# Two transformer blocks with convolution, sparse and linear attention, cross-attention and FFN

A Trainium2 kernel in Tile, and a series of changes to it. Each change is traced through the code, then its result is given.

The kernel runs two transformer blocks on 256 tokens; activations and weights are split into high and low F32R parts so that products keep nearly fp32 precision. Long products accumulate on PE in the two `acc` tiles of `pacc`, short ones in the four `ps` tiles of `pps`, and the vector and scalar engines move the sums to SBUF. Attention-like work is written as Python generators held in the list `chains`: `tick()`, called after each weight piece in `cm_pair` and `tm_part`, advances each of them by one `yield`, and `finish()` runs them to the end. The semaphores are derived from the order in which accesses are issued, so a reader waits only for writes issued ahead of it. Tiles of one tag share that tag's `bufs` slots, and a slot is free again once all accesses to its tile are done.

## The inputs

The reference program's inputs, by name, type and shape:

~~~text
x: float32 [1, 256, 2048]
w_in: float32 [1, 2048, 18688]
pool_w: float32 [1, 4, 256, 256]
pool_scale: float32 [1, 1024]
sgu_ln_g: float32 [1, 1024]
sgu_ln_b: float32 [1, 1024]
sgu_w: float32 [1, 8, 128, 128]
sgu_b: float32 [1, 8, 128]
attn_sinks: float32 [1, 16]
rel_bias: float32 [32, 16]
conv_w: float32 [1, 31, 1024]
conv_b: float32 [1, 1024]
conv_ln_g: float32 [1, 1024]
conv_ln_b: float32 [1, 1024]
w_branch: float32 [1, 4, 1024, 2048]
w_out: float32 [1, 2048, 2048]
ln_g: float32 [1, 2048]
ln_b: float32 [1, 2048]
mem_2: float32 [1, 256, 2048]
g_mix_2: float32 [1, 2048]
w_in_2: float32 [1, 2048, 5672]
b_nsa_gate_2: float32 [1, 24]
g_q_2: float32 [1, 128]
g_kc_2: float32 [1, 128]
g_ks_2: float32 [1, 128]
g_kw_2: float32 [1, 128]
pe_k_2: float32 [1, 32, 128]
pe_v_2: float32 [1, 32, 128]
w_ck1_2: float32 [1, 4096, 256]
w_ck2_2: float32 [1, 256, 128]
w_cv1_2: float32 [1, 4096, 256]
w_cv2_2: float32 [1, 256, 128]
g_nsa_out_2: float32 [1, 128]
w_gk2_2: float32 [1, 16, 512]
b_gk_2: float32 [1, 512]
g_gla_out_2: float32 [1, 256]
w_out_2: float32 [1, 2048, 2048]
g_cross_2: float32 [1, 2048]
g_mem_2: float32 [1, 2048]
w_cq_2: float32 [1, 2048, 512]
w_ck_2: float32 [1, 2048, 512]
w_cv_2: float32 [1, 2048, 512]
g_cq_2: float32 [1, 128]
g_ck_2: float32 [1, 128]
w_co_2: float32 [1, 512, 2048]
g_ffn_2: float32 [1, 2048]
w_gu_2: float32 [1, 2048, 11264]
w_down_2: float32 [1, 5632, 2048]
~~~

## The kernel

This version passes the check below. Parts that the changes do not touch are left out, as marked.

~~~python
import math
import itertools
from contextlib import ExitStack
import concourse.bass as bass
import concourse.tile as tile
from concourse import mybir
from concourse.masks import make_identity
from concourse._compat import with_exitstack
F32 = mybir.dt.float32
F32R = mybir.dt.float32r
BF16 = mybir.dt.bfloat16
AF = mybir.ActivationFunctionType
ALU = mybir.AluOpType
AX = mybir.AxisListType
PSUM = bass.MemoryType.PSUM
P = 128
T = 256
D = 2048
W = 1024
DFF = 5632
NFF = DFF // P
CONV_K = 31
ALPHA = 2 ** 0.25
LN_EPS = 1e-5
EPS = 1e-6
NCMP = 15
TM = 552
@with_exitstack
def tile_two_blocks(ctx: ExitStack, tc: tile.TileContext, a: dict, out, parts=(1, 2)):
    nc = tc.nc
    V, S, PE, G = nc.vector, nc.scalar, nc.tensor, nc.gpsimd
    cst = ctx.enter_context(tc.tile_pool(name="cst", bufs=1))
    st = ctx.enter_context(tc.tile_pool(name="st", bufs=3))
    ev = ctx.enter_context(tc.tile_pool(name="ev", bufs=4))
    sm = ctx.enter_context(tc.tile_pool(name="sm", bufs=4))
    pacc = ctx.enter_context(tc.tile_pool(name="pacc", bufs=2, space=PSUM))
    pps = ctx.enter_context(tc.tile_pool(name="pps", bufs=4, space=PSUM))
    ident = cst.tile([P, P], F32, name="ident")
    make_identity(nc, ident)
    ones = cst.tile([P, P], F32, name="ones")
    V.memset(ones, 1.0)
    eps = cst.tile([P, 3], F32, name="eps")
# ... lines 43 to 45 left out
    def hi(offset=5000):
        return tc.high_priority(offset=offset)
    chains = []
    def chain(g):
        if next(g, chains) is not chains:
            chains.append(g)
        return g
    def tick():
        for g in list(chains):
            if next(g, chains) is chains:
                chains.remove(g)
    def finish(*gs):
        for g in gs or list(chains):
            for _ in g:
                pass
            if g in chains:
                chains.remove(g)
    def load_half(src, n=1024, cuts=1):
        wf = st.tile([P, 1024], F32, name="wf", bufs=4)
        wh = st.tile([P, 1024], F32R, name="wh")
        wl = st.tile([P, 1024], F32R, name="wl")
# ... lines 67 to 73 left out
    def load_w(src):
        return [load_half(src[:, 0:1024]), load_half(src[:, 1024:2048])]
    def split(dst, src):
        S.copy(dst[:, :, 0:T], src)
        V.tensor_sub(dst[:, :, T:2 * T], src, dst[:, :, 0:T].bitcast(F32))
    def new_acc():
        return pacc.tile([P, 2, 512], F32, name="acc")
    def ps_tile():
        return pps.tile([P, 512], F32, name="ps")
    def cm_block(acc, e, w, nk, x, k0=0, first=True, last=True):
        wh, wl, o = w
        for k in range(nk):
# ... lines 86 to 90 left out
            else:
                PE.matmul(acc[:, e, 0:T], lhsT=wl[:, lhs], rhs=x(k0 + k)[:, 0:T], start=False, stop=False)
                PE.matmul(acc[:, e, :], lhsT=wh[:, lhs], rhs=x(k0 + k), start=begin, stop=True)
    def cm_pair(srcs, x, pre=None):
        acc = new_acc()
        for i in range(2):
            for e, src in enumerate(srcs):
                wh, wl = pre if pre is not None and (i, e) == (0, 0) else load_half(src[:, 1024 * i:1024 * (i + 1)])
                cm_block(acc, e, (wh, wl, 0), 8, x, k0=8 * i, first=i == 0, last=i == 1)
                tick()
        return acc
    def cm_sum(dst, acc, n=2):
        lo = ev.tile([P, 2, T], F32, name="lo", bufs=2)
        with hi():
            S.copy(lo[:, :n, :], acc[:, :n, T:2 * T])
            return V.tensor_add(dst, acc[:, :n, 0:T], lo[:, :n, :])
    def tm_part(acc, src, g0, g1, nk, n, x):
        for g in range(g0, g1):
            wh, wl = load_half(src(g // 2)[:, (g % 2) * 2 * n:(g % 2 + 1) * 2 * n], 2 * n)
            for kk in range(2):
                k = g * 2 + kk
                cols = slice(kk * n, (kk + 1) * n)
                for h in range(2):
                    xh = x(k)[:, h * P:(h + 1) * P]
                    xl = x(k)[:, T + h * P:T + (h + 1) * P]
                    PE.matmul(acc[:, h, :n], lhsT=xh, rhs=wh[:, cols], start=k == 0, stop=False)
                    PE.matmul(acc[:, h, :n], lhsT=xh, rhs=wl[:, cols], start=False, stop=False)
                    PE.matmul(acc[:, h, :n], lhsT=xl, rhs=wh[:, cols], start=False, stop=k == nk - 1)
            tick()
    def tm_chunk(src, nk, n, x):
        acc = new_acc()
        tm_part(acc, src, 0, nk // 2, nk, n, x)
        return acc
    def rsqrt(dst, src, bias, scale):
        S.activation(dst, src, AF.Sqrt, bias=bias, scale=scale)
        V.reciprocal(dst, dst)
    def bc(ap, n):
        return ap.unsqueeze(2).to_broadcast([ap.shape[0], ap.shape[1], n])
    def bc_mid(ap, n):
        return ap.unsqueeze(1).to_broadcast([ap.shape[0], n, ap.shape[1]])
    act = ctx.enter_context(tc.tile_pool(name="act", bufs=2))
    rbp = ctx.enter_context(tc.tile_pool(name="rbp", bufs=1))
    x16 = ctx.enter_context(tc.tile_pool(name="x16", bufs=1))
    mkv = ctx.enter_context(tc.tile_pool(name="mkv", bufs=1))
    yact_ctx = ExitStack()
    ctx.enter_context(yact_ctx)
    yact = yact_ctx.enter_context(tc.tile_pool(name="yact", bufs=2))
    def act_pair(pool, name):
        t = [pool.tile([P, 8, 512], F32R, name=name) for _ in range(2)]
        return t, (lambda k: t[k // 8][:, k % 8, :])
    def row_bc(pool, name, src, n, **kw):
        t = pool.tile([P, n], F32, name=name, **kw)
        nc.sync.dma_start(t, src.partition_broadcast(P))
        return t
    def block1():
        with ExitStack() as c1:
            sd = c1.enter_context(tc.tile_pool(name="sd", bufs=3))
            s8 = c1.enter_context(tc.tile_pool(name="s8", bufs=4))
            def s8t():
                return s8.tile([P, 8, T], F32, name="s8")
            pv = mkv.tile([P, 280], F32, name="cv")
            xt, x = act_pair(act, "xa")
            pre = None
            for q in range(8):
                xs = ev.tile([P, 2, T], F32, name="ev")
# ... lines 156 to 163 left out
            def sec(col, j, pre=None):
                b = col // P + 2 * j
                return cm_pair([a["win"][b], a["win"][b + 1]], x, pre)
            def silu_sec(col, pre=None, after=None):
                g = s8t()
                for j in range(4):
                    acc = sec(col, j, pre if j == 0 else None)
                    sl = slice(2 * j, 2 * j + 2)
                    cm_sum(g[:, sl, :], acc)
                    sg = ev.tile([P, 2, T], F32, name="ev")
                    S.activation(sg, g[:, sl, :], AF.Sigmoid)
                    last = V.tensor_mul(g[:, sl, :], g[:, sl, :], sg)
                    if after is not None:
                        after(last, j)
                return g
            def yt():
                t = yact.tile([P, 8, 512], F32R, name="ya")
                return t, (lambda k: t[:, k, :])
            ga = silu_sec(1024, pre)
            mixt, mixx = yt()
            with tc.tile_pool(name="poolp", bufs=1) as pp:
                inv = row_bc(pp, "inv", a["inv"], 64).rearrange("p (g t) -> p g t", g=4)
                for hf in range(2):
                    ap = pp.tile([P, 4, 272], F32, name="ap", bufs=2)
# ... lines 188 to 191 left out
                    b0 = pp.tile([P, 4, 272], F32, name="b0")
                    b1 = pp.tile([P, 4, 272], F32, name="b1")
# ... lines 194 to 202 left out
                    for o, s in got:
                        gi = 2 * hf + o // 2
                        m = ev.tile([P, 2, T], F32, name="ev")
# ... lines 206 to 210 left out
            lnr = s8.tile([P, 2, W], F32, name="s8")
            nc.sync.dma_start(lnr[:, 0, :], a["sgu_ln_g"].partition_broadcast(P))
            nc.sync.dma_start(lnr[:, 1, :], a["sgu_ln_b"].partition_broadcast(P))
            sw = s8.tile([P, 2, 8, P], F32, name="s8")
# ... lines 215 to 218 left out
            v = s8.tile([P, 2, W], F32, name="s8")
            vv = mkv.tile([P, 2, P], F32, name="ck")
# ... lines 221 to 228 left out
            for h in range(2):
                bs = sm.tile([P, 2, 6], F32, name="bs")
                mv = sm.tile([P, 2], F32, name="mv")
                for i in range(2):
                    V.bn_stats(bs[:, i, :], v[:, h, i * 512:(i + 1) * 512])
                V.bn_aggr(mv, bs)
                rsqrt(mv[:, 1:2], mv[:, 1:2], eps[:, 0:1], 1.0)
                V.tensor_scalar(v[:, h, :], v[:, h, :], mv[:, 0:1], mv[:, 1:2], op0=ALU.subtract, op1=ALU.mult)
                V.tensor_mul(v[:, h, :], v[:, h, :], lnr[:, 0, :])
                V.tensor_add(v[:, h, :], v[:, h, :], lnr[:, 1, :])
            ug = silu_sec(4096)
            yat, ya = yt()
            pw = load_w(a["poolw"])
            for g in range(4):
# ... lines 243 to 246 left out
                t = ev.tile([P, 2, T], F32, name="ev")
# ... lines 248 to 251 left out
            for j in range(4):
                acc = sec(2048, j)
                t = ev.tile([P, 2, T], F32, name="ev")
# ... lines 255 to 257 left out
            for j in range(4):
# ... lines 259 to 265 left out
                sp = ev.tile([P, 2, T], F32, name="ev")
                V.tensor_add(sp.rearrange("p e (n t) -> p e n t", n=2), psv.rearrange("p e (n t) -> p e n t", n=2),
                             sw[:, 1, 2 * j:2 * j + 2, :].unsqueeze(2).to_broadcast([P, 2, 2, P]))
                V.tensor_mul(sp, sp, ug[:, 2 * j:2 * j + 2, :])
                split(ybt[:, 2 * j:2 * j + 2, :], sp)
            c2 = ExitStack()
            c1.enter_context(c2)
            cp = c2.enter_context(tc.tile_pool(name="cp", bufs=1))
            glu = cp.tile([P, 8, 286], F32, name="glu")
            V.memset(glu[:, :, 0:30], 0.0)
            cy = s8t()
            for j in range(4):
                sg = ev.tile([P, 2, T], F32, name="ev")
                cm_sum(sg, sec(8448, j))
                S.activation(sg, sg, AF.Sigmoid)
                t = ev.tile([P, 2, T], F32, name="ev")
                cm_sum(t, sec(7424, j))
                V.tensor_mul(glu[:, 2 * j:2 * j + 2, 30:], t, sg)
            taps = iter([(c, k) for c in range(8) for k in range(CONV_K)])
            def conv(last, n):
                with tc.issue_after(last.ins):
                    for c, k in itertools.islice(taps, n):
                        y, w = cy[:, c, :], cw[:, c, k:k + 1]
                        if k == 0:
                            V.tensor_scalar(y, glu[:, c, 0:T], w, cb[:, c:c + 1], op0=ALU.mult, op1=ALU.add)
                        else:
                            V.scalar_tensor_tensor(y, glu[:, c, k:k + T], w, y, op0=ALU.mult, op1=ALU.add)
            gd = silu_sec(9472, after=lambda last, j: conv(last, 8))
            merged = x16.tile([P, 16, T], F32, name="x16")
            def merge(i, y, first=False, after=None):
                for j in range(8):
                    g = ev.tile([P, 2, T], F32, name="ev")
                    cm_sum(g, sec(10496 + i * D, j))
                    S.activation(g, g, AF.Sigmoid)
                    acc = new_acc()
                    for e, (wh, wl) in enumerate(load_w(a["wbr"][i, j])):
                        cm_block(acc, e, (wh, wl, 0), 8, y)
                    p = ev.tile([P, 2, T], F32, name="ev")
                    cm_sum(p, acc)
                    m = merged[:, 2 * j:2 * j + 2, :]
                    if first:
                        last = V.tensor_mul(m, g, p)
                    else:
                        V.tensor_mul(p, p, g)
                        last = V.tensor_add(m, m, p)
                    if after is not None:
                        after(last, j)
            merge(0, ya, first=True, after=lambda last, j: conv(last, 14))
            ap_ = c2.enter_context(tc.tile_pool(name="ap", bufs=2))
            kT = ev.tile([P, T], F32, name="ev")
            kd = ap_.tile([P, 2, T], F32, name="kd", bufs=1)
            sink = row_bc(ap_, "sink", a["sinks"], 16, bufs=1)
            acc = cm_pair([a["win"][6144 // P]], x)
            cm_sum(kT.unsqueeze(1), acc, n=1)
            V.tensor_copy(kd[0:64, 0, :], kT[0:64, :])
            V.tensor_copy(kd[64:128, 1, :], kT[64:128, :])
            nc.sync.dma_start(kd[64:128, 0, :], kT[0:64, :])
            nc.sync.dma_start(kd[0:64, 1, :], kT[64:128, :])
            qT = s8t()
            for j in range(4):
                conv(cm_sum(qT[:, 2 * j:2 * j + 2, :], sec(5120, j)), 10)
            gc = silu_sec(6400, after=lambda last, j: conv(last, 10))
            yct, yc = yt()
            def weights(b):
                kv = b // 4
                bt = ap_.tile([P, 2, T], F32, name="bt")
                nc.sync.dma_start(bt, a["bias"][:, 2 * b:2 * b + 2, :])
                G.affine_select(out=bt, in_=bt, pattern=[[0, 2], [-1, T]], compare_op=ALU.is_ge, fill=-1e30,
                                base=P, channel_multiplier=1)
                G.affine_select(out=bt, in_=bt, pattern=[[0, 2], [1, T]], compare_op=ALU.is_ge, fill=-1e30,
                                base=-1, channel_multiplier=-1)
                pr = ap_.tile([P, 2, 384], F32, name="pr")
                for hh in range(2):
                    rows = slice(64 * hh, 64 * hh + 64)
                    ps = ps_tile()
                    PE.matmul(ps[:, 0:P], lhsT=qT[rows, b, 0:P], rhs=kd[rows, kv, 0:P], start=True, stop=True)
                    PE.matmul(ps[:, P:384], lhsT=qT[rows, b, P:T], rhs=kd[rows, kv, :], start=True, stop=True)
                    V.scalar_tensor_tensor(pr[:, hh, 0:P], ps[:, 0:P], 0.125, bt[:, hh, P:T], op0=ALU.mult, op1=ALU.add)
                    V.scalar_tensor_tensor(pr[:, hh, P:384], ps[:, P:384], 0.125, bt[:, hh, :], op0=ALU.mult, op1=ALU.add)
                stt = sm.tile([P, 4, 4], F32, name="stt")
                m, l, es = stt[:, 0, :], stt[:, 1, :], stt[:, 2, :]
                m2 = m.rearrange("p (h n) -> p h n", h=2)
                sk = bc(sink[:, 2 * b:2 * b + 2], 2)
                V.tensor_reduce(m2[:, :, 0:1], pr[:, :, 0:P], axis=AX.X, op=ALU.max)
                V.tensor_reduce(m2[:, :, 1:2], pr[:, :, P:384], axis=AX.X, op=ALU.max)
                V.tensor_tensor(m2, m2, sk, op=ALU.max)
                V.tensor_sub(es.rearrange("p (h n) -> p h n", h=2), sk, m2)
                V.tensor_scalar_mul(m, m, -1.0)
                S.activation(es, es, AF.Exp)
                for hh in range(2):
                    for n, sl in enumerate((slice(0, P), slice(P, 384))):
                        i = 2 * hh + n
                        S.activation(pr[:, hh, sl], pr[:, hh, sl], AF.Exp, bias=m[:, i:i + 1], accum_out=l[:, i:i + 1])
                V.tensor_add(l, l, es)
                V.reciprocal(l, l)
                for hh in range(2):
                    for n, sl in enumerate((slice(0, P), slice(P, 384))):
                        i = 2 * hh + n
                        V.tensor_scalar_mul(pr[:, hh, sl], pr[:, hh, sl], l[:, i:i + 1])
                return pr
            def attention():
                prs = {0: weights(0)}
                yield
                for b in range(8):
                    kv = b // 4
                    if b < 7:
                        prs[b + 1] = weights(b + 1)
                    yield
                    yield
                    pr = prs.pop(b)
                    pts = []
                    for hh in range(2):
                        pt = ps_tile()
                        for n in range(3):
                            PE.transpose(pt[:, n * P:(n + 1) * P], pr[:, hh, n * P:(n + 1) * P], ident)
                        pts.append(ap_.tile([P, 384], F32, name="pts"))
                        S.copy(pts[hh], pt[:, :384])
                    yield
                    po = ps_tile()
                    for hh in range(2):
                        o = po[64 * hh:64 * hh + 64, 0:T]
                        PE.matmul(o, lhsT=vv[:, 0, kv * 64:kv * 64 + 64], rhs=pts[hh][:, 0:T], start=True, stop=False)
                        PE.matmul(o[:, P:T], lhsT=vv[:, 1, kv * 64:kv * 64 + 64], rhs=pts[hh][:, T:384], start=False,
                                  stop=True)
                    yo = ap_.tile([P, 1, T], F32, name="yo", bufs=1)
                    V.tensor_mul(yo[:, 0, :], po[:, 0:T], gc[:, b, :])
                    split(yct[:, b:b + 1, :], yo)
                    yield
                    yield
            att = chain(attention())
            merge(1, yb, after=lambda last, j: conv(last, 4))
            finish(att)
            ydt, yd = yt()
            t = sd.tile([P, T], F32, name="sd")
            V.tensor_reduce(t, cy.rearrange("p c t -> p t c"), axis=AX.X, op=ALU.add)
            ps = ps_tile()
            PE.matmul(ps[:, 0:T], lhsT=ones, rhs=t, start=True, stop=True)
            V.scalar_tensor_tensor(cy, bc_mid(ps[:, 0:T], 8), -1.0 / W, cy, op0=ALU.mult, op1=ALU.add)
            ps = ps_tile()
            for j in range(4):
                sq = sd.tile([P, 2, T], F32, name="sd")
# ... lines 407 to 409 left out
            rs = sd.tile([P, T], F32, name="sd")
            rsqrt(rs, ps[:, 0:T], eps[:, 0:1], 1.0 / W)
            for j in range(4):
                sl = slice(2 * j, 2 * j + 2)
# ... lines 414 to 416 left out
                sg = sd.tile([P, 2, T], F32, name="sd")
# ... lines 418 to 422 left out
            mt = [yact.tile([P, 8, 512], F32R, name="ya") for _ in range(2)]
            def merged_split(last, j):
                with hi():
                    split(mt[j // 4][:, (2 * j) % 8:(2 * j) % 8 + 2, :], merged[:, 2 * j:2 * j + 2, :])
            merge(3, yd, after=merged_split)
        return lambda k: mt[k // 8][:, k % 8, :]
    def out_proj(x1, wname, nk, y, alpha=None, done=None):
        accs = {}
        ng = nk // 2
        order = [(0, 0, ng // 2), (1, 0, ng // 2), (0, ng // 2, ng), (1, ng // 2, ng), (2, 0, ng), (3, 0, ng)]
        for n, g0, g1 in order:
            if g0 == 0:
                accs[n] = new_acc()
            acc = accs[n]
            tm_part(acc, lambda g: a[wname][n, g], g0, g1, nk, 512, y)
            if g1 < ng:
                continue
            sl = slice(n * 512, (n + 1) * 512)
            with hi():
                if alpha is None:
                    for h in range(2):
                        V.tensor_add(x1[:, h, sl], x1[:, h, sl], acc[:, h, :])
                else:
                    V.scalar_tensor_tensor(x1[:, :, sl], x1[:, :, sl], alpha, acc, op0=ALU.mult, op1=ALU.add)
            if done is not None:
                done(n, sl)
    def late_rms(pool, xin, g, dst):
        ss = sm.tile([P, 2, 4], F32, name="lss", bufs=1)
        rb = rbp.tile([P, T], F32, name="lrb")
        def done(n, sl):
            with hi():
                xg = pool.tile([P, 2, 512], F32, name="lxg", bufs=2)
                V.tensor_mul(xg, xin[:, :, sl], bc_mid(g[:, sl], 2))
                for q in range(2):
                    ps = ps_tile()
                    for e in range(2):
                        for h in range(2):
                            PE.transpose(ps[:, e * T + h * P:e * T + (h + 1) * P],
                                         xg[:, h, (2 * q + e) * P:(2 * q + e + 1) * P], ident)
                    k = 4 * n + 2 * q
                    split(dst[k // 8][:, k % 8:k % 8 + 2, :], ps.rearrange("p (e t) -> p e t", e=2))
                for h in range(2):
                    S.activation(xg[:, h, :], xin[:, h, sl], AF.Square, accum_out=ss[:, h, n:n + 1])
        def fin():
            with hi():
                r = sm.tile([P, 2], F32, name="lr")
                V.tensor_reduce(r, ss, axis=AX.X, op=ALU.add)
                rsqrt(r, r, eps[:, 1:2], 1.0 / D)
                t = ev.tile([P, 2, P], F32, name="ev")
                ps = ps_tile()
                for h in range(2):
                    V.tensor_scalar_mul(t[:, h, :], ones, r[:, h:h + 1])
                    PE.matmul(ps[:, h * P:(h + 1) * P], lhsT=t[:, h, :], rhs=ident, start=True, stop=True)
                V.tensor_copy(rb, ps[:, 0:T])
            return rb
        return done, fin
    def rms_to(xin, gname, dst):
        with tc.tile_pool(name="rn", bufs=2) as rp:
            g = row_bc(rp, "grow", a[gname], D, bufs=1)
            hr = []
            for h in range(2):
                r = rp.tile([P, D], F32, name="hrow")
                ss = sm.tile([P, 1], F32, name="ss")
                S.activation(r, xin[:, h, :], AF.Square, accum_out=ss)
                rsqrt(ss, ss, eps[:, 1:2], 1.0 / D)
                V.scalar_tensor_tensor(r, xin[:, h, :], ss, g, op0=ALU.mult, op1=ALU.mult)
                hr.append(r)
# ... lines 490 to 496 left out
    def chan_rms(xT, g, n):
        for o in range(0, n, 512):
            w = min(512, n - o)
            sq = ev.tile([P, 512], F32, name="ev")
            S.activation(sq[:, :w], xT[:, o:o + w], AF.Square)
            yield
            ps = ps_tile()
            PE.matmul(ps[:, :w], lhsT=ones, rhs=sq[:, :w], start=True, stop=True)
            r = ev.tile([P, 512], F32, name="ev")
            rsqrt(r[:, :w], ps[:, :w], eps[:, 1:2], 1.0 / P)
            V.scalar_tensor_tensor(xT[:, o:o + w], xT[:, o:o + w], g, r[:, :w], op0=ALU.mult, op1=ALU.mult)
    def query_rms(acc, qT, j, g, ss, rb=None):
        t = qT[:, 2 * j:2 * j + 2, :]
        cm_sum(t, acc)
        if rb is not None:
            V.tensor_mul(t, t, bc_mid(rb, 2))
        sq = ev.tile([P, 2, T], F32, name="ev")
        S.activation(sq, t, AF.Square)
        yield
        pq = ps_tile()
        for e in range(2):
            for h in range(2):
                c = 2 * e + h
                PE.matmul(pq[:, c:c + 1], lhsT=sq[:, e, h * P:(h + 1) * P], rhs=ones[:, 0:1], start=True, stop=True)
        V.tensor_copy(ss[:, 4 * j:4 * j + 4], pq[:, 0:4])
        V.tensor_scalar_mul(t, t, g)
    pv2 = cst.tile([P, 6], F32, name="pv2")
    ck = mkv.tile([P, 4, T], F32, name="ck")
    cv = mkv.tile([P, 2, 512], F32, name="cv")
    def memory_norm():
        nc.sync.dma_start(pv2, a["pv2"])
        ht, hx = act_pair(act, "xa")
        with tc.tile_pool(name="mem", bufs=1) as mp:
            mem = mp.tile([P, 2, D], F32, name="mem")
            nc.sync.dma_start(mem, a["mem"])
            rms_to(mem, "g_mem", ht)
        return hx
    def memory_kv(hx):
        for j in range(2):
            acc = cm_pair([a["wck"][2 * j], a["wck"][2 * j + 1]], hx)
            cm_sum(ck[:, 2 * j:2 * j + 2, :], acc)
            chain(chan_rms(ck[:, 2 * j:2 * j + 2, :].rearrange("p h t -> p (h t)"), pv2[:, 5:6], 512))
        acc = tm_chunk(lambda g: a["wcv"][0, g], 16, 512, hx)
        S.copy(cv, acc)
        finish()
    def mixers(x1):
# ... lines 543 to 545 left out
        with ExitStack() as c2:
            t8 = c2.enter_context(tc.tile_pool(name="t8", bufs=1))
            gates = t8.tile([P, 2, 24], F32, name="gates")
            bg = row_bc(t8, "bg", a["b_gate"], 24)
            valid = t8.tile([P, 2], F32, name="valid")
            nc.sync.dma_start(valid, a["valid"])
            kl = t8.tile([P, 4, T], F32, name="kl")
            la = t8.tile([P, 2, 2, 512], F32R, name="la")
            lm = t8.tile([P, 7, P], BF16, name="lm")
            mm = t8.tile([P, 9, P], F32R, name="mm")
            xk = t8.tile([P, 4, P], F32, name="xk")
            dq = t8.tile([P, 8], F32, name="dq")
            ssg = t8.tile([P, 8], F32, name="ssg")
            aT = t8.tile([17, T], F32, name="aT")
            ks = t8.tile([P, 4, T], F32, name="ks")
            vc = t8.tile([NCMP, 2, P], F32, name="vc")
            qT = t8.tile([P, 8, T], F32, name="qT")
            rq = t8.tile([P, 16], F32, name="rq")
            kcT = t8.tile([P, 2 * NCMP], F32, name="kcT")
            dist = t8.tile([P, T], F32, name="dist")
            tm = t8.tile([P, 2, TM], F32, name="tm")
            blh = act.tile([P, 2, 32, 60], F32R, name="xa")
            vr = act.tile([P, 2, 2, W], F32, name="xa")
# ... lines 569 to 571 left out
            def sec(b):
                return cm_pair([a["win2"][b], a["win2"][b + 1]], hx)
# ... lines 574 to 578 left out
            for q in range(2):
                t = ev.tile([P, 512], F32, name="ev")
# ... lines 581 to 583 left out
            for q in range(3):
                t = ev.tile([P, 384], F32, name="ev")
# ... lines 586 to 594 left out
            with tc.tile_pool(name="cs", bufs=1) as cs:
                pe = cs.tile([P, 2, 32], F32, name="pe")
                nc.sync.dma_start(pe, a["peT"])
                wc2 = cs.tile([P, 2, 2, P], F32, name="wc2")
                nc.sync.dma_start(wc2, a["wc2"])
                two = cs.tile([60, 30], F32, name="two")
                V.tensor_add(two, ident[0:60, 0:30], ident[0:60, 30:60])
                kc = cs.tile([P, 4, T], F32, name="kc")
                blk = cs.tile([P, 32, 30], F32, name="blk")
                wgk = cs.tile([17, 512], F32, name="wgk")
                nc.sync.dma_start(wgk, a["wgk"])
                for h in range(2):
                    ps = ps_tile()
                    PE.matmul(ps, lhsT=aT[:, h * P:(h + 1) * P], rhs=wgk, start=True, stop=True)
                    t = ev.tile([P, 512], F32, name="ev")
# ... lines 610 to 639 left out
                def compressed(i):
                    hid2 = cs.tile([60, 256], F32, name="hid2")
# ... lines 642 to 644 left out
                    hid = cs.tile([30, 256], F32, name="hid")
# ... lines 646 to 651 left out
                    hT = cs.tile([P, 2, 30], F32, name="hT")
# ... lines 653 to 666 left out
                def queries(j):
                    chain(query_rms(sec(2 * j), qT, j, pv2[:, 0:1], rq))
                def keys(j):
                    cm_sum(ks[:, 2 * j:2 * j + 2, :], sec(8 + 2 * j))
                    chain(chan_rms(ks[:, 2 * j:2 * j + 2, :].rearrange("p h t -> p (h t)"), pv2[:, 2 + j:3 + j], 512))
                def compress():
                    for i in range(2):
                        for g in range(8):
                            yield
                            hidden(i, g)
                        yield
                        yield from compressed(i)
# ... lines 679 to 684 left out
            nb = c2.enter_context(tc.tile_pool(name="nb", bufs=2))
            mixn = nb.tile([P, 2, 8, P], F32, name="mixn", bufs=1)
            ssn = nb.tile([P, 16], F32, name="ssn", bufs=1)
            cb = nb.tile([P, 16, NCMP], F32, name="cb", bufs=1)
            nc.sync.dma_start(cb, a["cbias"])
            pc = nb.tile([P, 16, NCMP], F32, name="pc", bufs=1)
            rsqrt(rq, rq, eps[:, 2:3], 1.0)
            ps = ps_tile()
            psv = ps[:, 0:16 * NCMP].rearrange("p (c n) -> p c n", c=16)
            for c in range(16):
                kv = c // 8
                PE.matmul(psv[:, c, :], lhsT=qT[:, c // 2, (c % 2) * P:(c % 2 + 1) * P],
                          rhs=kcT[:, kv * NCMP:(kv + 1) * NCMP], start=True, stop=True)
            V.tensor_mul(pc, psv, bc(rq, NCMP))
            V.tensor_add(pc, pc, cb)
            mc = sm.tile([P, 16], F32, name="mc", bufs=1)
# ... lines 701 to 709 left out
            def weights(j, c, bh):
                e, n = c // 2, c % 2
                h, kv, nk = 2 * j + e, j // 2, P * (n + 1)
                ps = ps_tile()
                sv = ps[:, 0:2 * nk].rearrange("p (s k) -> p s k", s=2)
                for s in range(2):
                    PE.matmul(sv[:, s, :], lhsT=qT[:, h, n * P:(n + 1) * P], rhs=ks[:, 2 * s + kv, 0:nk],
                              start=True, stop=True)
                pr = nb.tile([P, 2, T], F32, name="pr")
                V.scalar_tensor_tensor(pr[:, :, 0:nk], sv, rq[:, 4 * j + c:4 * j + c + 1], bc_mid(bh[:, T - nk:T], 2),
                                       op0=ALU.mult, op1=ALU.add)
                stt = sm.tile([P, 2, 2], F32, name="st2")
                m, l = stt[:, 0, :], stt[:, 1, :]
                V.tensor_reduce(m, pr[:, :, 0:nk], axis=AX.X, op=ALU.max, negate=True)
                for s in range(2):
                    S.activation(pr[:, s, 0:nk], pr[:, s, 0:nk], AF.Exp, bias=m[:, s:s + 1], accum_out=l[:, s:s + 1])
                V.reciprocal(l, l)
                V.tensor_mul(l, l, gv[:, 1:3, h, n])
                for s in range(2):
                    V.tensor_scalar_mul(pr[:, s, 0:nk], pr[:, s, 0:nk], l[:, s:s + 1])
                return pr
            def sparse():
                prs = {}
                def begin(c):
                    if c % 2 == 0:
                        bh = prs["bh"] = nb.tile([P, T], F32, name="bh", bufs=1)
                        G.tensor_scalar_mul(bh, dist, 2.0 ** -(c // 2 + 1))
                    prs[c] = weights(c // 4, c % 4, prs["bh"])
                begin(0)
                yield
                for i in range(16):
                    j, c = i // 4, i % 4
                    n, kv = c % 2, j // 2
                    if c == 0:
                        pcT = nb.tile([NCMP, 4, P], F32, name="pcT", bufs=1)
# ... lines 745 to 749 left out
                    if i < 15:
                        begin(i + 1)
                    pr = prs.pop(i)
                    pt = ps_tile()
                    for s in range(2):
# ... lines 755 to 757 left out
                    pts = nb.tile([P, 512], F32, name="pts")
                    S.copy(pts[:, :2 * P * (n + 1)], pt[:, :2 * P * (n + 1)])
                    yield
                    o = po[:, c * P:(c + 1) * P]
                    PE.matmul(o, lhsT=pcT[:, c, :], rhs=vc[:, kv, :], start=True, stop=False)
# ... lines 763 to 767 left out
                    if c == 3:
# ... lines 769 to 771 left out
                        V.tensor_reduce(ssn.rearrange("p (n h) -> p n h", n=2)[:, :, 2 * j:2 * j + 2], pov, axis=AX.X,
                                        op=ALU.add)
                    yield
                rsqrt(ssn, ssn, eps[:, 1:2], 1.0 / P)
                mv_ = mixn.rearrange("p n h d -> p (n h) d")
                V.tensor_mul(mv_, mv_, bc(ssn, P))
                V.tensor_mul(mv_, mv_, bc_mid(gno, 16))
            gno = row_bc(nb, "gno", a["g_nsa_out"], P, bufs=1)
            sp = chain(sparse())
            for j in range(2):
                cm_sum(kl[:, 2 * j:2 * j + 2, :], sec(20 + 2 * j))
            for n in range(2):
                acc = tm_chunk(lambda g: a["wvr"][n, g], 16, 512, hx)
                with hi():
                    S.copy(vl[:, :, n * 512:(n + 1) * 512], acc)
            finish(sp)
            ql = t8.tile([P, 4, T], F32, name="ks")
            for j in range(2):
                t = ql[:, 2 * j:2 * j + 2, :]
                cm_sum(t, sec(16 + 2 * j))
                S.mul(t, t, P ** -0.5)
            gx = act.tile([P, 4096], F32, name="xa")
            og = gx[:, 2048:].rearrange("p (n h d) -> p n h d", n=2, h=4)
            ps = ps_tile()
            for j in range(2):
                t = ev.tile([P, 2, T], F32, name="ev")
                V.tensor_mul(t, ql[:, 2 * j:2 * j + 2, :], kl[:, 2 * j:2 * j + 2, :])
                for e in range(2):
                    for n in range(2):
# ... lines 801 to 803 left out
            X = gx[:, 0:2048].rearrange("p (l h t) -> p l h t", l=8, h=2)
            def factors(j, n):
                for e in range(2):
                    h = 2 * j + e
                    for q in range(2):
# ... lines 809 to 813 left out
                        S.activation(X[:, 4 * q:4 * q + 4, e, :], ps.rearrange("p (l t) -> p l t", l=4), AF.Exp)
                qh = ql[:, 2 * j:2 * j + 2, n * P:(n + 1) * P]
                kh = kl[:, 2 * j:2 * j + 2, n * P:(n + 1) * P]
                if n == 0:
# ... lines 818 to 826 left out
            def levels(j, n):
                ats = []
                for e in range(2):
                    h = 2 * j + e
                    at = nb.tile([P, 2, P], F32, name="at")
# ... lines 832 to 846 left out
            def outputs(j, n, ats):
                for e, at in enumerate(ats):
# ... lines 849 to 857 left out
                    jk = ev.tile([P, 512], F32, name="ev")
                    S.activation(jk[:, 0:256], og[:, n, h, :], AF.Square, accum_out=ssg[:, 4 * n + h:4 * n + h + 1])
            def linear():
                factors(0, 0)
                yield
                for i in range(4):
                    yield
                    ats = levels(i // 2, i % 2)
                    if i < 3:
                        factors((i + 1) // 2, (i + 1) % 2)
                    yield
                    outputs(i // 2, i % 2, ats)
                    yield
                rsqrt(ssg, ssg, eps[:, 1:2], 1.0 / 256)
                ov = og.rearrange("p n h d -> p (n h) d")
                V.tensor_mul(ov, ov, bc(ssg, 256))
                V.tensor_mul(ov, ov, bc_mid(ggo, 8))
            ggo = nb.tile([P, 512], F32, name="pts")[:, 0:256]
            nc.sync.dma_start(ggo, a["g_gla_out"].partition_broadcast(P))
            chain(linear())
            def to_hl(dst, src):
                for j in range(4):
# ... lines 880 to 886 left out
            for g in range(2):
                for n in range(2):
                    tm_part(accs[n], lambda q: a["wvr"][2 + n, q], 4 * g, 4 * g + 4, 16, 512, hx)
            finish()
            mt, mx = act_pair(yact, "ya")
            to_hl(mt[0], lambda n, h: mixn[:, n, h, :])
            of = og.rearrange("p n h d -> p n (h d)")
            for n in range(2):
                with hi():
                    S.copy(rl[:, :, n * 512:(n + 1) * 512], accs[n])
                    for h in range(2):
                        sl = slice(n * 512, (n + 1) * 512)
                        sg = ev.tile([P, 512], F32, name="ev")
                        S.activation(sg, rl[:, h, sl], AF.Sigmoid)
                        V.tensor_mul(of[:, h, sl], of[:, h, sl], rl[:, h, sl])
                        V.tensor_mul(of[:, h, sl], of[:, h, sl], sg)
            to_hl(mt[1], lambda n, h: of[:, n, h * P:(h + 1) * P])
        return mx
    def cross(x1, ynsa):
        xt, xx = act_pair(act, "xa")
        cr_ctx = ExitStack()
        yact_ctx.enter_context(cr_ctx)
        cr = cr_ctx.enter_context(tc.tile_pool(name="cr", bufs=2, reuse_waits="tile"))
        g = row_bc(cr, "grow", a["g_cross"], D, bufs=1)
        done, fin = late_rms(cr, x1, g, xt)
        out_proj(x1, "wout2", 16, ynsa, done=done)
        rb = fin()
        cq = cr.tile([P, 4, T], F32, name="cq", bufs=1)
        rq = cr.tile([P, 8], F32, name="rcq", bufs=1)
        ot = cr.tile([P, 4, 512], F32R, name="ot", bufs=1)
        prs = {}
        def scores(h):
            ps = ps_tile()
            sv = ps.rearrange("p (n m) -> p n m", n=2)
            for n in range(2):
                PE.matmul(sv[:, n, :], lhsT=cq[:, h, n * P:(n + 1) * P], rhs=ck[:, h, :], start=True, stop=True)
            stt = sm.tile([P, 2, 2], F32, name="st2")
            m, l = stt[:, 0, :], stt[:, 1, :]
            V.tensor_reduce(m, sv, axis=AX.X, op=ALU.max, negate=True)
            V.tensor_mul(m, m, rq[:, 2 * h:2 * h + 2])
            prs[h] = pr = cr.tile([P, 2, T], F32, name="cpr")
            for n in range(2):
                S.activation(pr[:, n, :], sv[:, n, :], AF.Exp, bias=m[:, n:n + 1], scale=rq[:, 2 * h + n:2 * h + n + 1],
                             accum_out=l[:, n:n + 1])
            V.reciprocal(l, l)
            for n in range(2):
                V.tensor_scalar_mul(pr[:, n, :], pr[:, n, :], l[:, n:n + 1])
        def values(h):
            pr = prs[h]
            pt = ps_tile()
            for n in range(2):
                for k in range(2):
                    PE.transpose(pt[:, k * T + n * P:k * T + (n + 1) * P], pr[:, n, k * P:(k + 1) * P], ident)
            pts = cr.tile([P, 2, T], F32, name="cpts")
            S.copy(pts, pt.rearrange("p (k t) -> p k t", k=2))
            po = ps_tile()
            for k in range(2):
                PE.matmul(po[:, 0:T], lhsT=cv[:, k, h * P:(h + 1) * P], rhs=pts[:, k, :], start=k == 0, stop=k == 1)
            split(ot[:, h:h + 1, :], po[:, 0:T].unsqueeze(1))
        for j in range(2):
            finish(chain(query_rms(cm_pair([a["wcq"][2 * j], a["wcq"][2 * j + 1]], xx), cq, j, pv2[:, 4:5], rq, rb)))
            rsqrt(rq[:, 4 * j:4 * j + 4], rq[:, 4 * j:4 * j + 4], eps[:, 2:3], 1.0)
            scores(2 * j)
            if j == 1:
                values(1)
            scores(2 * j + 1)
            values(2 * j)
        values(3)
        ht, hx = act_pair(act, "xa")
        g = row_bc(cr, "grow", a["g_ffn"], D, bufs=1)
        done, fin = late_rms(cr, x1, g, ht)
        out_proj(x1, "wco", 4, lambda k: ot[:, k, :], done=done)
        return hx, fin()
    def ffn(x1, hx, rb):
        with tc.tile_pool(name="ffp", bufs=1, reuse_waits="tile") as fp:
            ff = fp.tile([P, NFF, 512], F32R, name="ff")
            rb2 = bc_mid(rb, 2)
            for j in range(NFF // 2):
                g = ev.tile([P, 2, T], F32, name="ev")
                cm_sum(g, cm_pair([a["wgu"][2 * j], a["wgu"][2 * j + 1]], hx))
                V.tensor_mul(g, g, rb2)
                S.activation(g, g, AF.Silu)
                u = ev.tile([P, 2, T], F32, name="ev")
                cm_sum(u, cm_pair([a["wgu"][NFF + 2 * j], a["wgu"][NFF + 2 * j + 1]], hx))
                V.tensor_mul(u, u, rb2)
                V.tensor_mul(u, u, g)
                split(ff[:, 2 * j:2 * j + 2, :], u)
            def store(n, sl):
                for h, q in enumerate((nc.sync, nc.scalar)):
                    q.dma_start(out[h * P:(h + 1) * P, sl], x1[:, h, sl])
            out_proj(x1, "wdown", NFF, lambda k: ff[:, k, :],
                     done=store)
    if 1 in parts:
        y = block1()
        hm = memory_norm() if 2 in parts else None
        x1 = x16.tile([P, 2, D], F32, name="x16")
        nc.sync.dma_start(x1, a["x"])
        bs = sm.tile([P, 2, 4, 6], F32, name="bs8", bufs=1)
        def stats(n, sl):
            with hi():
                for h in range(2):
                    V.bn_stats(bs[:, h, n, :], x1[:, h, sl])
        with tc.tile_pool(name="lnp", bufs=1) as lp:
# ... lines 990 to 994 left out
            with hi():
                for h in range(2):
                    mv = sm.tile([P, 2], F32, name="mv")
                    V.bn_aggr(mv, bs[:, h])
                    rsqrt(mv[:, 1:2], mv[:, 1:2], eps[:, 0:1], 1.0)
                    V.tensor_scalar(x1[:, h, :], x1[:, h, :], mv[:, 0:1], mv[:, 1:2], op0=ALU.subtract, op1=ALU.mult)
                    V.tensor_mul(x1[:, h, :], x1[:, h, :], lg)
                    V.tensor_add(x1[:, h, :], x1[:, h, :], lb)
    else:
        x1 = x16.tile([P, 2, D], F32, name="x16")
# ... lines 1005 to 1009 left out
    y = mixers(x1)
    hx, rb = cross(x1, y)
    yact_ctx.close()
    ffn(x1, hx, rb)
def _layout(i):
    import numpy as np
# ... lines 1016 to 1018 left out
    def cm(w):
        k, n = w.shape
        return c(w.reshape(k // P, P, n // P, P).transpose(2, 1, 0, 3)).reshape(n // P, P, k)
    def tm(w, n):
        k, m = w.shape
        return c(w.reshape(k // 512, 4, P, m // n, n).transpose(3, 0, 2, 1, 4)).reshape(m // n, k // 512, P, 4 * n)
    def rows(w):
        return c(w.reshape(2, P, -1).transpose(1, 0, 2))
    def chan(w):
        return w.reshape(-1, P).T
# ... lines 1029 to 1096 left out
def kernel(**inputs):
# ... lines 1098 to 1104 left out
    for name, v in _layout(inputs).items():
        arrays[f"in_{name}_dram"] = v = _np.ascontiguousarray(v)
        args[name] = nc.dram_tensor(f"in_{name}_dram", v.shape, _mybir.dt.from_np(v.dtype), kind="ExternalInput").ap()
    out = nc.dram_tensor("out_0_dram", (T, D), F32, kind="ExternalOutput").ap()
# ... lines 1109 to 1113 left out
~~~

## The check

Each version is built for the chip and then run in the instruction-level simulator with its race detector on. The run must end, and the outputs must be finite and agree with the reference within bounds. A version can fail by a data race (a PSUM bank conflict among them), a semaphore race, a deadlock, NaN or inf, wrong values, a read of memory that it has not written, or a refusal by the build. The simulator fills memory that was never written with NaN and refuses most reads of bytes that still belong to an earlier tile. Tile gives a tile its slot at its first write; tiles of one tag take their slots in the order in which the code first writes them, while other ready work may be reordered; a deadlock over slots is found when the kernel is built.

## Change 1, to the kernel above

This one passes the check and is taken as given; some later changes start from it.

~~~diff
--- before.py
+++ after.py
@@ -392,9 +392,9 @@
                     split(yct[:, b:b + 1, :], yo)
                     yield
                     yield
-            att = chain(attention())
+            chain(attention())
             merge(1, yb, after=lambda last, j: conv(last, 4))
-            finish(att)
+            finish()
             ydt, yd = yt()
             t = sd.tile([P, T], F32, name="sd")
             V.tensor_reduce(t, cy.rearrange("p c t -> p t c"), axis=AX.X, op=ALU.add)
~~~

## Change 2, to the kernel above

~~~diff
--- before.py
+++ after.py
@@ -943,15 +943,17 @@
             for k in range(2):
                 PE.matmul(po[:, 0:T], lhsT=cv[:, k, h * P:(h + 1) * P], rhs=pts[:, k, :], start=k == 0, stop=k == 1)
             split(ot[:, h:h + 1, :], po[:, 0:T].unsqueeze(1))
+        def heads(j, acc):
+            yield from query_rms(acc, cq, j, pv2[:, 4:5], rq, rb)
+            rsqrt(rq[:, 4 * j:4 * j + 4], rq[:, 4 * j:4 * j + 4], eps[:, 2:3], 1.0)
+            yield
+            scores(2 * j)
+            scores(2 * j + 1)
+            yield
+            values(2 * j)
+            values(2 * j + 1)
         for j in range(2):
-            finish(chain(query_rms(cm_pair([a["wcq"][2 * j], a["wcq"][2 * j + 1]], xx), cq, j, pv2[:, 4:5], rq, rb)))
-            rsqrt(rq[:, 4 * j:4 * j + 4], rq[:, 4 * j:4 * j + 4], eps[:, 2:3], 1.0)
-            scores(2 * j)
-            if j == 1:
-                values(1)
-            scores(2 * j + 1)
-            values(2 * j)
-        values(3)
+            chain(heads(j, cm_pair([a["wcq"][2 * j], a["wcq"][2 * j + 1]], xx)))
         ht, hx = act_pair(act, "xa")
         g = row_bc(cr, "grow", a["g_ffn"], D, bufs=1)
         done, fin = late_rms(cr, x1, g, ht)
~~~

The change moves each pair of cross-attention heads into a generator `heads`, run by ticks instead of straight-line code after each `cm_pair`. Two things are to be checked: whether `values` has written each slice of `ot` before the `out_proj` matmuls on `"wco"` that read it are issued, and whether the two `cpr` slots suffice for the order of `scores` and `values`.

`heads(0)` stops at the `yield` of `query_rms` and the second `cm_pair` then ticks 4 times; the third tick issues `values(0)` and `values(1)` and ends it. `heads(1)` is chained after that `cm_pair` and has three stages left: the rest of `query_rms`, the two `scores`, the two `values`. For `"wco"`, `nk` is 4 and `ng` is 2, so `order` starts `(0, 0, 1), (1, 0, 1), (0, 1, 2)`. `tm_part` ticks behind its matmuls. Its first two calls read `ot[:, 0, :]` and `ot[:, 1, :]`, and their two ticks take `heads(1)` through `scores(3)`. The third call has `g` = 1, so `k` is 2 and 3, and its matmuls are issued while `values(2)` and `values(3)` still stand behind them, at the next tick.

The two `cpr` slots suffice: `scores(0)` and `scores(1)` fill them, and `values(0)` and `values(1)` read both before `scores(2)` is issued. The third `tm_part`, however, has no earlier write of `ot[:, 2, :]` or `ot[:, 3, :]` to wait for. PE reads bytes of `ot` that are not yet written, and on a chip `accs[0]` would sum stale data.

Verdict: it reads memory that it has not written, or goes out of bounds.

Result: the version read memory that it had not written, or went out of bounds.

~~~text
RuntimeError: Attempt to read data for sbuf tensor ot_14728 (id: 2185) accessed memory that's potentially conflicting with
  - ks_13170 (line 788, id: 1975)
~~~

## Change 3, on top of change 1

~~~diff
--- before.py
+++ after.py
@@ -324,7 +324,6 @@
             qT = s8t()
             for j in range(4):
                 conv(cm_sum(qT[:, 2 * j:2 * j + 2, :], sec(5120, j)), 10)
-            gc = silu_sec(6400, after=lambda last, j: conv(last, 10))
             yct, yc = yt()
             def weights(b):
                 kv = b // 4
@@ -363,9 +362,13 @@
                         i = 2 * hh + n
                         V.tensor_scalar_mul(pr[:, hh, sl], pr[:, hh, sl], l[:, i:i + 1])
                 return pr
+            prs = {}
+            def gate_part(last, j):
+                conv(last, 10)
+                if j == 2:
+                    prs[0] = weights(0)
+            gc = silu_sec(6400, after=gate_part)
             def attention():
-                prs = {0: weights(0)}
-                yield
                 for b in range(8):
                     kv = b // 4
                     if b < 7:
@@ -784,12 +787,12 @@
                 acc = tm_chunk(lambda g: a["wvr"][n, g], 16, 512, hx)
                 with hi():
                     S.copy(vl[:, :, n * 512:(n + 1) * 512], acc)
-            finish(sp)
-            ql = t8.tile([P, 4, T], F32, name="ks")
+            ql = rl[:, 0, :].rearrange("p (h t) -> p h t", h=4)
             for j in range(2):
                 t = ql[:, 2 * j:2 * j + 2, :]
                 cm_sum(t, sec(16 + 2 * j))
                 S.mul(t, t, P ** -0.5)
+            finish(sp)
             gx = act.tile([P, 4096], F32, name="xa")
             og = gx[:, 2048:].rearrange("p (n h d) -> p n h d", n=2, h=4)
             ps = ps_tile()
@@ -943,19 +946,22 @@
             for k in range(2):
                 PE.matmul(po[:, 0:T], lhsT=cv[:, k, h * P:(h + 1) * P], rhs=pts[:, k, :], start=k == 0, stop=k == 1)
             split(ot[:, h:h + 1, :], po[:, 0:T].unsqueeze(1))
+        def heads(j, acc):
+            yield from query_rms(acc, cq, j, pv2[:, 4:5], rq, rb)
+            rsqrt(rq[:, 4 * j:4 * j + 4], rq[:, 4 * j:4 * j + 4], eps[:, 2:3], 1.0)
+            yield
+            scores(2 * j)
+            scores(2 * j + 1)
+            yield
+            values(2 * j)
+            values(2 * j + 1)
         for j in range(2):
-            finish(chain(query_rms(cm_pair([a["wcq"][2 * j], a["wcq"][2 * j + 1]], xx), cq, j, pv2[:, 4:5], rq, rb)))
-            rsqrt(rq[:, 4 * j:4 * j + 4], rq[:, 4 * j:4 * j + 4], eps[:, 2:3], 1.0)
-            scores(2 * j)
-            if j == 1:
-                values(1)
-            scores(2 * j + 1)
-            values(2 * j)
-        values(3)
+            chain(heads(j, cm_pair([a["wcq"][2 * j], a["wcq"][2 * j + 1]], xx)))
         ht, hx = act_pair(act, "xa")
         g = row_bc(cr, "grow", a["g_ffn"], D, bufs=1)
         done, fin = late_rms(cr, x1, g, ht)
         out_proj(x1, "wco", 4, lambda k: ot[:, k, :], done=done)
+        finish()
         return hx, fin()
     def ffn(x1, hx, rb):
         with tc.tile_pool(name="ffp", bufs=1, reuse_waits="tile") as fp:
~~~

The change issues `weights(0)` inside the gate computation, places `ql` in `rl[:, 0, :]` with `finish(sp)` after it, and runs the cross heads as chained generators with a `finish()` after `out_proj`. Two things are to be checked: whether nothing overwrites `rl[:, 0, :]` until the last read of `ql`, and whether every slice of `ot` is written before `out_proj` reads it.

`ql` is written by `cm_sum(t, sec(16 + 2 * j))` and `S.mul(t, t, P ** -0.5)`, and read in the product with `kl` and inside `linear()`, for instance by `qh` in `factors`. The copies into `vl` are issued earlier. `S.copy(rl[:, :, n * 512:(n + 1) * 512], accs[n])` stands after the bare `finish()` that runs `linear()` to its end, and its tracked write-after-read dependency holds it behind those reads even under `hi()`. `rl[:, 0, :]` is safe.

`values(0)` and `values(1)` are issued at the third tick of the second `cm_pair`. `heads(1)`, chained next, still needs three resumptions: the rest of `query_rms`, `scores(2)` with `scores(3)`, then `values(2)` with `values(3)`. `out_proj` on `"wco"` has `ng` = 2 and starts with `(0, 0, 1), (1, 0, 1), (0, 1, 2)`. Two calls of `tm_part` give two ticks. The third has `g` = 1 and issues matmuls on `ot[:, 2, :]` and `ot[:, 3, :]` ahead of its own tick, which is the one that writes them. The added `finish()` stands behind all six calls, so PE reads unwritten bytes of `ot`.

Verdict: it reads memory that it has not written, or goes out of bounds.

Result: the version read memory that it had not written, or went out of bounds.

~~~text
RuntimeError: Attempt to read data for sbuf tensor ot_14727 (id: 2184) accessed memory that's potentially conflicting with
  - ks_10802 (line 563, id: 1597)
~~~

## Change 4, on top of change 1

~~~diff
--- before.py
+++ after.py
@@ -324,7 +324,6 @@
             qT = s8t()
             for j in range(4):
                 conv(cm_sum(qT[:, 2 * j:2 * j + 2, :], sec(5120, j)), 10)
-            gc = silu_sec(6400, after=lambda last, j: conv(last, 10))
             yct, yc = yt()
             def weights(b):
                 kv = b // 4
@@ -363,9 +362,13 @@
                         i = 2 * hh + n
                         V.tensor_scalar_mul(pr[:, hh, sl], pr[:, hh, sl], l[:, i:i + 1])
                 return pr
+            prs = {}
+            def gate_part(last, j):
+                conv(last, 10)
+                if j == 2:
+                    prs[0] = weights(0)
+            gc = silu_sec(6400, after=gate_part)
             def attention():
-                prs = {0: weights(0)}
-                yield
                 for b in range(8):
                     kv = b // 4
                     if b < 7:
@@ -434,6 +437,8 @@
             if g0 == 0:
                 accs[n] = new_acc()
             acc = accs[n]
+            if g0 > 0:
+                finish()
             tm_part(acc, lambda g: a[wname][n, g], g0, g1, nk, 512, y)
             if g1 < ng:
                 continue
@@ -784,12 +789,12 @@
                 acc = tm_chunk(lambda g: a["wvr"][n, g], 16, 512, hx)
                 with hi():
                     S.copy(vl[:, :, n * 512:(n + 1) * 512], acc)
-            finish(sp)
-            ql = t8.tile([P, 4, T], F32, name="ks")
+            ql = rl[:, 0, :].rearrange("p (h t) -> p h t", h=4)
             for j in range(2):
                 t = ql[:, 2 * j:2 * j + 2, :]
                 cm_sum(t, sec(16 + 2 * j))
                 S.mul(t, t, P ** -0.5)
+            finish(sp)
             gx = act.tile([P, 4096], F32, name="xa")
             og = gx[:, 2048:].rearrange("p (n h d) -> p n h d", n=2, h=4)
             ps = ps_tile()
@@ -943,19 +948,22 @@
             for k in range(2):
                 PE.matmul(po[:, 0:T], lhsT=cv[:, k, h * P:(h + 1) * P], rhs=pts[:, k, :], start=k == 0, stop=k == 1)
             split(ot[:, h:h + 1, :], po[:, 0:T].unsqueeze(1))
+        def heads(j, acc):
+            yield from query_rms(acc, cq, j, pv2[:, 4:5], rq, rb)
+            rsqrt(rq[:, 4 * j:4 * j + 4], rq[:, 4 * j:4 * j + 4], eps[:, 2:3], 1.0)
+            yield
+            scores(2 * j)
+            scores(2 * j + 1)
+            yield
+            values(2 * j)
+            values(2 * j + 1)
         for j in range(2):
-            finish(chain(query_rms(cm_pair([a["wcq"][2 * j], a["wcq"][2 * j + 1]], xx), cq, j, pv2[:, 4:5], rq, rb)))
-            rsqrt(rq[:, 4 * j:4 * j + 4], rq[:, 4 * j:4 * j + 4], eps[:, 2:3], 1.0)
-            scores(2 * j)
-            if j == 1:
-                values(1)
-            scores(2 * j + 1)
-            values(2 * j)
-        values(3)
+            chain(heads(j, cm_pair([a["wcq"][2 * j], a["wcq"][2 * j + 1]], xx)))
         ht, hx = act_pair(act, "xa")
         g = row_bc(cr, "grow", a["g_ffn"], D, bufs=1)
         done, fin = late_rms(cr, x1, g, ht)
         out_proj(x1, "wco", 4, lambda k: ot[:, k, :], done=done)
+        finish()
         return hx, fin()
     def ffn(x1, hx, rb):
         with tc.tile_pool(name="ffp", bufs=1, reuse_waits="tile") as fp:
~~~

The change issues `weights(0)` during the gate computation, places `ql` in `rl`, chains the cross heads, and adds `finish()` inside `out_proj` where `g0 > 0` and after it in `cross`. Two things are to be checked: whether each `ot` slice is written before the `tm_part` that reads it, and whether `rl[:, 0, :]` stays free of other writes until `ql` is last read.

The second `cm_pair` ticks 4 times, and its third tick takes `heads(0)` through `values(0)` and `values(1)` to its end. For `"wco"`, `ng` is 2 and `order` is `(0, 0, 1), (1, 0, 1), (0, 1, 2), (1, 1, 2), (2, 0, 2), (3, 0, 2)`. The first two entries read slices 0 and 1 of `ot`, and their ticks bring `heads(1)` past `scores(3)`. The third has `g0` = 1, so `finish()` runs first and issues `values(2)` and `values(3)`; only then does `tm_part` read slices 2 and 3. The last three entries come later still. Each slice is thus written ahead of its reads, and the tracked dependency makes PE wait. The `acc` of `heads(1)` was already read by `cm_sum` when `chain` first advanced it, so the two `acc` slots are free for `accs[0]` and `accs[1]`.

`ql` is read in the product with `kl` and in `linear()`. The copies into `vl` are issued ahead of `ql`. `S.copy(rl[:, :, n * 512:(n + 1) * 512], accs[n])` follows the bare `finish()` that ends `linear()`, and its write-after-read dependency keeps `hi()` from moving it forward.

Verdict: it passes the check.

Result: the version passed the check.

## Change 5, on top of change 4

~~~diff
--- before.py
+++ after.py
@@ -789,12 +789,12 @@
                 acc = tm_chunk(lambda g: a["wvr"][n, g], 16, 512, hx)
                 with hi():
                     S.copy(vl[:, :, n * 512:(n + 1) * 512], acc)
-            ql = rl[:, 0, :].rearrange("p (h t) -> p h t", h=4)
+            finish(sp)
+            ql = t8.tile([P, 4, T], F32, name="ks")
             for j in range(2):
                 t = ql[:, 2 * j:2 * j + 2, :]
                 cm_sum(t, sec(16 + 2 * j))
                 S.mul(t, t, P ** -0.5)
-            finish(sp)
             gx = act.tile([P, 4096], F32, name="xa")
             og = gx[:, 2048:].rearrange("p (n h d) -> p n h d", n=2, h=4)
             ps = ps_tile()
@@ -963,7 +963,6 @@
         g = row_bc(cr, "grow", a["g_ffn"], D, bufs=1)
         done, fin = late_rms(cr, x1, g, ht)
         out_proj(x1, "wco", 4, lambda k: ot[:, k, :], done=done)
-        finish()
         return hx, fin()
     def ffn(x1, hx, rb):
         with tc.tile_pool(name="ffp", bufs=1, reuse_waits="tile") as fp:
~~~

The change returns `ql` to a tile of tag `ks`, written after `finish(sp)`, and removes the `finish()` that followed the `"wco"` `out_proj` in `cross`. Two things are to be checked: whether the `finish()` inside `out_proj` drains `heads` before the `ot` slices it writes are read, and whether all of `sparse()`'s reads of `ks` are issued before `ql` takes that slot.

For `"wco"`, `ng` is 2, and the first two entries of `order`, `(0, 0, 1)` and `(1, 0, 1)`, read `ot` slices 0 and 1, written by `values(0)` and `values(1)` during the second `cm_pair`. Their two ticks take `heads(1)` past `scores(3)`. The third entry has `g0` = 1, so `finish()` issues `values(2)` and `values(3)` ahead of the matmuls on slices 2 and 3. The list is then empty, and neither `done` nor `fin` of `late_rms` chains anything, so the removed call had no generator to run.

`t8` has `bufs=1`, so `ks` and `ql` share one slot. `sparse()` reads `ks` in `weights` through `rhs=ks[:, 2 * s + kv, 0:nk]`. Since `chain(sparse())` there are 8 ticks from two `sec` calls and 16 from two `tm_chunk` calls. With one `yield` up front and two shown per trip, 24 ticks end trip 11, and `begin(13)` to `begin(15)` remain. `finish(sp)` issues them. The first write of `ql`, in `cm_sum`, is issued behind every one of these reads, and none of them needs `ql`, so the slot comes free.

Verdict: it passes the check.

Result: the version passed the check.

## Change 6, on top of change 4

~~~diff
--- before.py
+++ after.py
@@ -794,7 +794,6 @@
                 t = ql[:, 2 * j:2 * j + 2, :]
                 cm_sum(t, sec(16 + 2 * j))
                 S.mul(t, t, P ** -0.5)
-            finish(sp)
             gx = act.tile([P, 4096], F32, name="xa")
             og = gx[:, 2048:].rearrange("p (n h d) -> p n h d", n=2, h=4)
             ps = ps_tile()
~~~

The change removes the `finish(sp)` that followed the computation of `ql`, so whatever remains of `sparse()` runs at later ticks or at the later `finish()`. Two things are to be checked: whether the scaling of `mixn` at the end of `sparse()` is issued before `to_hl` reads `mixn`, and whether `ggo` can hold a `pts` slot without blocking what is left of `sparse()`.

`sp = chain(sparse())` puts `sparse()` in `chains` ahead of `linear()`. Its shown yields are one plus two for each of 16 trips, 33 in all. The ticks up to the end of `ql` are 8 for `kl`, 16 for the two `tm_chunk` calls and 8 for `sec(16 + 2 * j)`, so 32. That leaves `sparse()` at its last `yield`, with `rsqrt(ssn, ...)` and the two `V.tensor_mul(mv_, ...)` to come. The `tm_part` calls on `a["wvr"][2 + n, q]` tick again, and the bare `finish()` exhausts whatever is in `chains`. `to_hl(mt[0], ...)` stands below that `finish()`, so its reads of `mixn` are issued behind the scaling and wait for it.

Tag `pts` in `nb` has 2 slots. `sparse()` writes 16 such tiles, the last at tick 31, and `ggo` is the 17th. It takes a slot once an earlier `pts` tile has been read, and that reading needs nothing of `linear()`. `ggo` keeps its slot until `linear()` ends. The remainder of `sparse()` works on `ssn`, `mixn` and `gno` and asks for no `pts` tile, so nothing waits on `ggo`.

Verdict: it passes the check.

Result: the version passed the check.

## Change 7, to the kernel above

~~~diff
--- before.py
+++ after.py
@@ -784,8 +784,7 @@
                 acc = tm_chunk(lambda g: a["wvr"][n, g], 16, 512, hx)
                 with hi():
                     S.copy(vl[:, :, n * 512:(n + 1) * 512], acc)
-            finish(sp)
-            ql = t8.tile([P, 4, T], F32, name="ks")
+            ql = rl[:, 0, :].rearrange("p (h t) -> p h t", h=4)
             for j in range(2):
                 t = ql[:, 2 * j:2 * j + 2, :]
                 cm_sum(t, sec(16 + 2 * j))
~~~

The change removes `finish(sp)` and makes `ql` a view of `rl[:, 0, :]` in place of a new tile of tag `ks`. Two things are to be checked: whether no other write reaches `rl[:, 0, :]` between the first write of `ql` and its last read in `linear()`, and whether `sparse()` has completed `mixn` before `to_hl` reads it.

`ql` as a view of `rl[:, 0, :]` has 4 × 256 elements in a row of `W` = 1024. It is written by `cm_sum` and `S.mul`, behind both copies into `vl`, and read in the product with `kl` and in `linear()`. The next write through `rl` is `S.copy(rl[:, :, n * 512:(n + 1) * 512], accs[n])`, below the bare `finish()` that exhausts `linear()`. A tracked write-after-read dependency holds that copy behind the reads, `hi()` or not. `gx` is a new tile of tag `xa`; a slot is released only after all accesses to its tile, and `rl` still has accesses below `finish()`, so `gx` cannot take its bytes.

`sparse()` stays in `chains` without `finish(sp)`. Its shown yields are 1 + 2 × 16 = 33, and the 8 + 16 + 8 = 32 ticks up to the end of `ql` leave only the scaling of `mixn`. The ticks of the `wvr` `tm_part` calls resume it, and the bare `finish()` runs every listed generator to its end. `to_hl(mt[0], lambda n, h: mixn[:, n, h, :])` follows, so `mixn` is complete when it is read.

Verdict: it passes the check.

Result: the version passed the check.

## Change 8, on top of change 4

~~~diff
--- before.py
+++ after.py
@@ -948,17 +948,15 @@
             for k in range(2):
                 PE.matmul(po[:, 0:T], lhsT=cv[:, k, h * P:(h + 1) * P], rhs=pts[:, k, :], start=k == 0, stop=k == 1)
             split(ot[:, h:h + 1, :], po[:, 0:T].unsqueeze(1))
-        def heads(j, acc):
-            yield from query_rms(acc, cq, j, pv2[:, 4:5], rq, rb)
+        for j in range(2):
+            finish(chain(query_rms(cm_pair([a["wcq"][2 * j], a["wcq"][2 * j + 1]], xx), cq, j, pv2[:, 4:5], rq, rb)))
             rsqrt(rq[:, 4 * j:4 * j + 4], rq[:, 4 * j:4 * j + 4], eps[:, 2:3], 1.0)
-            yield
             scores(2 * j)
+            if j == 1:
+                values(1)
             scores(2 * j + 1)
-            yield
             values(2 * j)
-            values(2 * j + 1)
-        for j in range(2):
-            chain(heads(j, cm_pair([a["wcq"][2 * j], a["wcq"][2 * j + 1]], xx)))
+        values(3)
         ht, hx = act_pair(act, "xa")
         g = row_bc(cr, "grow", a["g_ffn"], D, bufs=1)
         done, fin = late_rms(cr, x1, g, ht)
~~~

The change replaces the chained `heads` generators in `cross` with straight-line code that finishes `query_rms` and then calls `scores` and `values` in a staggered order. Two things are to be checked: whether each `cpr` tile is read by its `values` call before a later `scores` call needs that slot, and whether all four slices of `ot` are written before `out_proj` reads them.

`cpr` is a tag of `cr` with 2 slots, written in `scores` and last read by the transposes in `values`. The calls now run in the order `scores(0)`, `scores(1)`, `values(0)`, then for `j` = 1 `scores(2)`, `values(1)`, `scores(3)`, `values(2)`, and `values(3)` after the loop. The first two calls fill both slots. `scores(2)` takes the one that `values(0)` has read, and `scores(3)` the one that `values(1)` has read. Each reader is issued ahead of the writer that needs its slot, so no wait closes a circle.

`values(h)` ends with `split(ot[:, h:h + 1, :], ...)`, so the same sequence writes slices 0, 1, 2 and 3 of `ot`, the last at `values(3)`, above `ht, hx = act_pair(act, "xa")` and the `"wco"` call of `out_proj`. All reads of `ot` by `tm_part` are issued behind the four writes and wait for them. `finish(chain(query_rms(...)))` exhausts its generator and removes it from `chains` on the spot, so `cq` and `rq` are written ahead of `scores`, and the `finish()` calls in and after `out_proj` find an empty list.

Verdict: it passes the check.

Result: the version passed the check.
